# A change to a kernel

A Trainium2 kernel in Tile. Each change is traced through the code before it is run; then its result is given, and at the end why.

## The inputs

From the reference program:

~~~python
D_MODEL = 1024
BATCH = 1
SEQ = 256
DEPTH = 2
N_A_LAYERS = DEPTH // 2
N_B_LAYERS = DEPTH - N_A_LAYERS
RMS_EPS = 1e-6
GATED_NORM_EPS = 1e-5
SSM_EXPAND = 2
SSM_D_INNER = SSM_EXPAND * D_MODEL
SSM_HEAD_DIM = 64
SSM_N_HEADS = SSM_D_INNER // SSM_HEAD_DIM
SSM_N_GROUPS = 8
SSM_D_STATE = 128
SSM_CONV = 4
SSM_CHUNK = 128
SSM_CONV_DIM = SSM_D_INNER + 2 * SSM_N_GROUPS * SSM_D_STATE
SSM_IN_DIM = SSM_D_INNER + SSM_CONV_DIM + SSM_N_HEADS
ATT_PATTERNS = ((128, 1), (512, 4), (2048, 16))
ATT_N_GROUPS = len(ATT_PATTERNS)
ATT_HEAD_DIM = 128
ATT_HEADS_PER_GROUP = 8
ATT_KV_HEADS_PER_GROUP = 2
ATT_Q_DIM = ATT_N_GROUPS * ATT_HEADS_PER_GROUP * ATT_HEAD_DIM
ATT_KV_DIM = ATT_N_GROUPS * ATT_KV_HEADS_PER_GROUP * ATT_HEAD_DIM
ATT_OUT_DIM = ATT_HEADS_PER_GROUP * ATT_HEAD_DIM
ROPE_DIM = ATT_HEAD_DIM // 4
ROPE_THETA = 500000.0
FFN_DIM = 2816
FFN_CONV = 3
kernel_name = 'yoco_mamba2_dilated_attn_hybrid'
~~~

The reference program's inputs, by name, type and shape:

~~~text
x: float32 [1, 256, 1024]
a_norm: float32 [1, 1024]
ssm_w_in: float32 [1, 1024, 6176]
ssm_conv_w: float32 [1, 4, 4096]
ssm_conv_b: float32 [1, 4096]
ssm_dt_bias: float32 [1, 32]
ssm_a_log: float32 [1, 32]
ssm_d: float32 [1, 32]
ssm_norm: float32 [1, 2048]
ssm_w_out: float32 [1, 2048, 1024]
kv_norm: float32 [1024]
w_kv: float32 [1024, 1536]
b_norm: float32 [1, 1024]
att_w_q: float32 [1, 1024, 3072]
att_w_o: float32 [1, 1024, 1024]
ffn_norm: float32 [2, 1024]
ffn_w_up: float32 [2, 1024, 5632]
ffn_conv_w: float32 [2, 3, 5632]
ffn_w_down: float32 [2, 2816, 1024]
final_norm: float32 [1024]
~~~

## The kernel

This version passes the check below.

~~~python
import numpy as np
from contextlib import ExitStack
import concourse.bass as bass
import concourse.tile as tile
from concourse import mybir
F32 = mybir.dt.float32
F32R = mybir.dt.float32r
AF = mybir.ActivationFunctionType
ALU = mybir.AluOpType
T = 256
D = 1024
KT = 8
NH = 32
NG = 8
DI = 2048
FT = 22
FFN = 2816
AH = 8
NEG = -1.0e30
EPS = 1e-6
GEPS = 1e-5
_PRM = [("a_norm", 8), ("kv_norm", 8), ("b_norm", 8), ("ffn_norm0", 8), ("ffn_norm1", 8),
        ("final_norm", 8), ("ssm_norm", 16), ("convw", 128), ("convb", 32),
        ("fconv0", 132), ("fconv1", 132), ("dt_bias", 32), ("a_log", 32), ("dskip", 32)]
_CST = [("ident", 128), ("tri", 128), ("upx", 128), ("mask0", 384), ("mask1", 768),
        ("cos", 256), ("sin", 256)]
def _offsets(spec):
    o, d = 0, {}
    for n, w in spec:
        d[n] = (o, o + w)
        o += w
    return d, o
PRM, NPRM = _offsets(_PRM)
CST, NCST = _offsets(_CST)
def trunk(ctx, tc, a, out):
    nc = tc.nc
    PE, ACT, DVE, POOL, SP = nc.tensor, nc.scalar, nc.vector, nc.gpsimd, nc.sync
    cp = ctx.enter_context(tc.tile_pool(name="consts", bufs=1))
    wp = ctx.enter_context(tc.tile_pool(name="weights", bufs=1))
    act = ctx.enter_context(tc.tile_pool(name="acts", bufs=1))
    wk = ctx.enter_context(tc.tile_pool(name="work", bufs=2))
    ps = ctx.enter_context(tc.tile_pool(name="psum", bufs=1, space=bass.MemoryType.PSUM))
    dr = ctx.enter_context(tc.tile_pool(name="dram", bufs=1, space=bass.MemoryType.DRAM))
    X = act.tile([128, KT, T], F32, name="X")
    for i in range(4):
        SP.dma_start(out=X[:, 2 * i:2 * i + 2, :], in_=a["x"][:, 2 * i:2 * i + 2, :])
    prm = cp.tile([128, NPRM], F32, name="prm")
    SP.dma_start(out=prm, in_=a["prm"])
    cst = cp.tile([128, NCST], F32, name="cst")
    def P(n):
        return prm[:, PRM[n][0]:PRM[n][1]]
    def C(n):
        return cst[:, CST[n][0]:CST[n][1]]
    ident, tri, upx = C("ident"), C("tri"), C("upx")
    ones = cp.tile([128, 128], F32, name="ones")
    DVE.memset(ones, 1.0)
    WB, RB = 5, 3
    def split(raw):
        n = raw.shape[-1]
        wh = wp.tile([128, 1024], F32R, tag="wh", bufs=WB, name="wh")
        ACT.copy(out=wh[:, :n], in_=raw)
        wl = wp.tile([128, 1024], F32R, tag="wl", bufs=WB, name="wl")
        DVE.tensor_tensor(out=wl[:, :n], in0=raw, in1=wh[:, :n].bitcast(F32), op=ALU.subtract)
        return wh, wl
    def load2(src):
        raw = wp.tile([128, 2048], F32, tag="raw", bufs=RB, name="raw")
        n = src.shape[-1]
        SP.dma_start(out=raw[:, :n], in_=src)
        r = []
        for o in range(0, n, 1024):
            r.append(split(raw[:, o:min(o + 1024, n)]))
        return r
    def hi_lo(xh, xl, x, w):
        ACT.activation(out=xh, in_=x, func=AF.Copy, scale=w)
        DVE.scalar_tensor_tensor(out=xl, in0=x, scalar=w, in1=xh.bitcast(F32),
                                 op0=ALU.mult, op1=ALU.subtract)
    class Stream:
        def __init__(self, ws, stats=True):
            self.ws = ws
            self.h = []
            self.l = []
            for i in range(len(ws)):
                self.h.append(act.tile([128, KT, T], F32R, tag=f"xh{i}", name="xh"))
                self.l.append(act.tile([128, KT, T], F32R, tag=f"xl{i}", name="xl"))
            self.acc = act.tile([128, T], F32, tag="sqacc", name="sqacc")
        def add(self, k):
            for i, w in enumerate(self.ws):
                hi_lo(self.h[i][:, k, :], self.l[i][:, k, :], X[:, k, :], P(w)[:, k:k + 1])
            add_sq(self.acc, k)
    def add_sq(acc, k):
        if k == 0:
            ACT.activation(out=acc, in_=X[:, 0, :], func=AF.Square)
        else:
            sq = wk.tile([128, T], F32, tag="sq", name="sq")
            ACT.activation(out=sq, in_=X[:, k, :], func=AF.Square)
            POOL.tensor_tensor(out=acc, in0=acc, in1=sq, op=ALU.add)
    def rstd_of(acc, bc=True):
        ss = ps.tile([128, 512], F32, tag="t3", name="ss")
        for c in range(2):
            PE.matmul(ss[:, c:c + 1], lhsT=acc[:, c * 128:c * 128 + 128], rhs=ones[:, 0:1],
                      start=True, stop=True)
        ms = wk.tile([128, 2], F32, tag="ms", name="ms")
        DVE.tensor_scalar(out=ms, in0=ss[:, 0:2], scalar1=1.0 / D, scalar2=EPS,
                          op0=ALU.mult, op1=ALU.add)
        col = act.tile([128, 2], F32, tag="rcol", bufs=2, name="rcol")
        POOL.tensor_tensor(out=col, in0=ms, in1=nhalf, op=ALU.pow)
        if not bc:
            return col, None
        dg = wk.tile([128, 2, 128], F32, tag="dg", bufs=1, name="dg")
        for c in range(2):
            DVE.tensor_scalar(out=dg[:, c, :], in0=ident, scalar1=col[:, c:c + 1], scalar2=None,
                              op0=ALU.mult)
        pb = ps.tile([128, 512], F32, tag="t3", name="pb")
        PE.matmul(pb[:, :T], lhsT=ones, rhs=dg.rearrange("p c q -> p (c q)"), start=True, stop=True)
        rb = act.tile([128, T], F32, tag="rbc", bufs=2, name="rbc")
        ACT.copy(out=rb, in_=pb[:, :T])
        return col, rb
    nhalf = cp.tile([128, 2], F32, name="nhalf")
    DVE.memset(nhalf, -0.5)
    def mm3(po, wh, wl, xh, xl, start, stop):
        PE.matmul(po, lhsT=wh, rhs=xh, start=start, stop=False)
        PE.matmul(po, lhsT=wh, rhs=xl, start=False, stop=False)
        PE.matmul(po, lhsT=wl, rhs=xh, start=False, stop=stop)
    def tile_a(po, units, xh, xl, nk):
        for k in range(nk):
            wh, wl = units[k // 8]
            c = (k % 8) * 128
            mm3(po, wh[:, c:c + 128], wl[:, c:c + 128], xh[:, k, :], xl[:, k, :], k == 0, k == nk - 1)
    def tile_b(po, units, xh, xl, n, kper):
        for c in range(2):
            t = slice(c * 128, c * 128 + 128)
            for k in range(KT):
                wh, wl = units[k // kper]
                o = (k % kper) * n
                wh, wl = wh[:, o:o + n], wl[:, o:o + n]
                PE.matmul(po[:, c, :], lhsT=xh[:, k, t], rhs=wh, start=k == 0, stop=False)
                PE.matmul(po[:, c, :], lhsT=xl[:, k, t], rhs=wh, start=False, stop=False)
                PE.matmul(po[:, c, :], lhsT=xh[:, k, t], rhs=wl, start=False, stop=k == KT - 1)
    def acc_bank(name="po"):
        return ps.tile([128, 2, T], F32, tag="acc", bufs=3, name=name)
    def conv(dst, u, w, b, taps):
        if b is None:
            ACT.activation(out=dst, in_=u, func=AF.Copy, scale=w[:, taps - 1:taps])
        else:
            ACT.activation(out=dst, in_=u, func=AF.Identity, scale=w[:, taps - 1:taps], bias=b)
        for s in range(1, taps):
            DVE.scalar_tensor_tensor(out=dst[:, s:], in0=u[:, :T - s], scalar=w[:, taps - 1 - s:taps - s],
                                     in1=dst[:, s:], op0=ALU.mult, op1=ALU.add)
    S = Stream(["a_norm"])
    for k in range(KT):
        S.add(k)
    xh, xl = S.h[0], S.l[0]
    u_dt = load2(a["w_dt"])
    SP.dma_start(out=cst, in_=a["cst"])
    col, rb = rstd_of(S.acc)
    rb2 = rb.unsqueeze(1).to_broadcast([128, 2, T])
    pdt = ps.tile([128, 512], F32, tag="t1", name="pdt")
    pdv = pdt[:, :64].rearrange("p (c h) -> p c h", c=2)
    tile_b(pdv, u_dt, xh, xl, 32, 8)
    dts = cp.tile([128, 2, 32], F32, name="dts")
    nea = cp.tile([128, 32], F32, name="nea")
    ACT.activation(out=nea, in_=P("a_log"), func=AF.Exp)
    DVE.tensor_scalar(out=nea, in0=nea, scalar1=-1.0, scalar2=None, op0=ALU.mult)
    dtr = wk.tile([128, 2, 32], F32, tag="dtr", bufs=1, name="dtr")
    for c in range(2):
        DVE.scalar_tensor_tensor(out=dtr[:, c, :], in0=pdv[:, c, :], scalar=col[:, c:c + 1],
                                 in1=P("dt_bias"), op0=ALU.mult, op1=ALU.add)
    e = wk.tile([128, 2, 32], F32, tag="dte", bufs=1, name="dte")
    DVE.scalar_tensor_tensor(out=e, in0=dtr, scalar=-1.0, in1=dtr, op0=ALU.mult, op1=ALU.min)
    ACT.activation(out=e, in_=e, func=AF.Exp)
    zz = wk.tile([128, 2, 32], F32, tag="dtz", bufs=1, name="dtz")
    DVE.tensor_scalar(out=zz, in0=e, scalar1=2.0, scalar2=None, op0=ALU.add)
    DVE.reciprocal(out=zz, in_=zz)
    DVE.tensor_tensor(out=zz, in0=zz, in1=e, op=ALU.mult)
    z2 = wk.tile([128, 2, 32], F32, tag="dtw", bufs=1, name="dtw")
    DVE.tensor_tensor(out=z2, in0=zz, in1=zz, op=ALU.mult)
    pl = wk.tile([128, 2, 32], F32, tag="dtp", bufs=1, name="dtp")
    DVE.tensor_scalar(out=pl, in0=z2, scalar1=1.0 / 17, scalar2=None, op0=ALU.mult)
    for m in (15, 13, 11, 9, 7, 5, 3):
        DVE.scalar_tensor_tensor(out=pl, in0=pl, scalar=1.0 / m, in1=z2, op0=ALU.add, op1=ALU.mult)
    DVE.scalar_tensor_tensor(out=pl, in0=pl, scalar=1.0, in1=zz, op0=ALU.add, op1=ALU.mult)
    DVE.tensor_scalar(out=dtr, in0=dtr, scalar1=0.0, scalar2=None, op0=ALU.max)
    DVE.scalar_tensor_tensor(out=dts, in0=pl, scalar=2.0, in1=dtr, op0=ALU.mult, op1=ALU.add)
    adt = wk.tile([128, 2, 32], F32, tag="adt", bufs=1, name="adt")
    DVE.tensor_tensor(out=adt, in0=dts, in1=nea.unsqueeze(1).to_broadcast([128, 2, 32]), op=ALU.mult)
    adf = adt.rearrange("p c h -> p (c h)")
    pac = ps.tile([128, 512], F32, tag="t2", name="pac")
    PE.matmul(pac[:, 0:64], lhsT=tri, rhs=adf, start=True, stop=True)
    PE.matmul(pac[:, 64:96], lhsT=upx, rhs=adt[:, 0, :], start=True, stop=True)
    acs = cp.tile([128, 96], F32, name="acs")
    DVE.tensor_copy(out=acs, in_=pac[:, 0:96])
    par = ps.tile([128, 512], F32, tag="t1", name="par")
    for c in range(2):
        PE.matmul(par[0:32, c * 128:c * 128 + 128], lhsT=adt[:, c, :], rhs=tri, start=True, stop=True)
    acr = wk.tile([32, 384], F32, tag="acr", bufs=1, name="acr")
    DVE.tensor_copy(out=acr[:, :T], in_=par[0:32, :T])
    DVE.tensor_copy(out=acr[:, T:], in_=par[0:32, 128:T])
    rows = dr.tile([32, 384], F32, name="rows")
    SP.dma_start(out=rows, in_=acr)
    gm = cp.tile([128, 384], F32, name="gm")
    DVE.tensor_copy(out=gm[:, 0:128], in_=tri)
    DVE.memset(gm[:, 128:256], 1.0)
    DVE.tensor_copy(out=gm[:, 256:384], in_=tri)
    dec = []
    def decay(g):
        d = act.tile([128, 4, 384], F32, tag=f"dec{g}", name="dec")
        SP.dma_start(out=d.rearrange("p h t -> p (h t)"),
                     in_=rows[4 * g:4 * g + 4, :].rearrange("h t -> (h t)").unsqueeze(0)
                     .to_broadcast([128, 4 * 384]))
        for j in range(4):
            h = 4 * g + j
            for b, (o, op) in enumerate(((h, ALU.subtract), (64 + h, ALU.add), (32 + h, ALU.subtract))):
                blk = d[:, j, 128 * b:128 * b + 128]
                DVE.tensor_scalar(out=blk, in0=blk, scalar1=acs[:, o:o + 1], scalar2=0.0,
                                  op0=op, op1=ALU.min)
        ACT.activation(out=d, in_=d, func=AF.Exp)
        dec.append(d)
    for g in range(NG):
        decay(g)
    ynh, ynl = [], []
    def inproj(g):
        st = {}
        bufs = {}
        for nm in ("bc", "xs"):
            po = acc_bank()
            us = load2(a["w_bc" if nm == "bc" else "w_xs"][g])
            for i in range(2):
                tile_a(po[:, i, :], [us[i]], xh, xl, KT)
            u = wk.tile([128, 2, T], F32, tag="C", name="u")
            DVE.tensor_tensor(out=u, in0=po, in1=rb2, op=ALU.mult)
            cv = wk.tile([128, 2, T], F32, tag="cv" + nm, name="cv")
            for i in range(2):
                ti = (16 + g + 8 * i) if nm == "bc" else 2 * g + i
                conv(cv[:, i, :], u[:, i, :], P("convw")[:, 4 * ti:4 * ti + 4],
                     P("convb")[:, ti:ti + 1], 4)
            ACT.activation(out=cv, in_=cv, func=AF.Silu)
            st[nm] = cv
        po = acc_bank()
        us = load2(a["w_z"][g])
        tile_b(po, us, xh, xl, 256, 4)
        zs = wk.tile([128, 2, T], F32, tag="zs", name="zs")
        for c in range(2):
            ACT.activation(out=zs[:, c, :], in_=po[:, c, :], func=AF.Silu, scale=col[:, c:c + 1])
        st["z"] = zs
        return st
    def ssd(g, st):
        d = dec[g]
        bt, ct = st["bc"][:, 0, :], st["bc"][:, 1, :]
        pg = ps.tile([128, 512], F32, tag="t3", name="pg")
        PE.matmul(pg[:, 0:256], lhsT=bt[:, 0:128], rhs=ct, start=True, stop=True)
        PE.matmul(pg[:, 256:384], lhsT=bt[:, 128:256], rhs=ct[:, 128:256], start=True, stop=True)
        gs = wk.tile([128, 384], F32, tag="gs", name="gs")
        DVE.tensor_tensor(out=gs, in0=pg[:, :384], in1=gm, op=ALU.mult)
        DVE.tensor_tensor(out=d, in0=d, in1=gs.unsqueeze(1).to_broadcast([128, 4, 384]), op=ALU.mult)
        px = ps.tile([128, 2, T], F32, tag="t1", name="px")
        for c in range(2):
            for i in range(2):
                PE.transpose(px[:, c, i * 128:i * 128 + 128], st["xs"][:, i, c * 128:c * 128 + 128], ident)
        pxv = px.rearrange("p c (h f) -> p c h f", f=64)
        xdt = wk.tile([128, 2, T], F32, tag="B", bufs=3, name="xdt")
        DVE.tensor_tensor(out=xdt.rearrange("p c (h f) -> p c h f", f=64), in0=pxv,
                          in1=dts[:, :, 4 * g:4 * g + 4].unsqueeze(3).to_broadcast([128, 2, 4, 64]),
                          op=ALU.mult)
        y1 = wk.tile([128, 2, T], F32, tag="B", bufs=3, name="y1")
        DVE.tensor_tensor(out=y1.rearrange("p c (h f) -> p c h f", f=64), in0=pxv,
                          in1=P("dskip")[:, 4 * g:4 * g + 4].unsqueeze(1).unsqueeze(3)
                          .to_broadcast([128, 2, 4, 64]), op=ALU.mult)
        py = ps.tile([128, 2, T], F32, tag="t2", name="py")
        for j in range(4):
            f = slice(64 * j, 64 * j + 64)
            PE.matmul(py[:, 0, f], lhsT=d[:, j, 0:128], rhs=xdt[:, 0, f], start=True, stop=True)
        for j in range(4):
            f = slice(64 * j, 64 * j + 64)
            PE.matmul(py[:, 1, f], lhsT=d[:, j, 128:256], rhs=xdt[:, 0, f], start=True, stop=False)
            PE.matmul(py[:, 1, f], lhsT=d[:, j, 256:384], rhs=xdt[:, 1, f], start=False, stop=True)
        DVE.tensor_tensor(out=y1, in0=py, in1=y1, op=ALU.add)
        y2 = wk.tile([128, 2, T], F32, tag="B", bufs=3, name="y2")
        DVE.tensor_tensor(out=y2, in0=y1, in1=st["z"], op=ALU.mult)
        sm = wk.tile([128, 2], F32, tag="sm", name="sm")
        for c in range(2):
            ACT.activation(out=y1[:, c, :], in_=y2[:, c, :], func=AF.Square, accum_out=sm[:, c:c + 1])
        DVE.tensor_scalar(out=sm, in0=sm, scalar1=1.0 / 256, scalar2=GEPS, op0=ALU.mult, op1=ALU.add)
        rs = wk.tile([128, 2], F32, tag="rs", name="rs")
        POOL.tensor_tensor(out=rs, in0=sm, in1=nhalf, op=ALU.pow)
        for c in range(2):
            DVE.tensor_scalar(out=y2[:, c, :], in0=y2[:, c, :], scalar1=rs[:, c:c + 1], scalar2=None,
                              op0=ALU.mult)
        pt = ps.tile([128, 2, T], F32, tag="s1", name="pt")
        for i in range(2):
            for c in range(2):
                PE.transpose(pt[:, i, c * 128:c * 128 + 128], y2[:, c, i * 128:i * 128 + 128], ident)
        yy = act.tile([128, 4, T], F32R, tag=f"dec{g}", name="yy")
        yh, yl = yy[:, 0:2, :], yy[:, 2:4, :]
        for i in range(2):
            hi_lo(yh[:, i, :], yl[:, i, :], pt[:, i, :], P("ssm_norm")[:, 2 * g + i:2 * g + i + 1])
        ynh.append(yh)
        ynl.append(yl)
    prev = None
    for g in range(NG):
        st = inproj(g)
        if prev is not None:
            ssd(g - 1, prev)
        prev = st
    ssd(NG - 1, prev)
    def residual(po, n, S):
        DVE.tensor_tensor(out=X[:, n, :], in0=po, in1=X[:, n, :], op=ALU.add)
        if S is not None:
            S.add(n)
    S = Stream(["ffn_norm0"])
    for n in range(KT):
        us = load2(a["w_out"][n])
        po = acc_bank()
        for k in range(16):
            wh, wl = us[k // 8]
            c = (k % 8) * 128
            mm3(po[:, 0, :], wh[:, c:c + 128], wl[:, c:c + 128], ynh[k // 2][:, k % 2, :],
                ynl[k // 2][:, k % 2, :], k == 0, k == 15)
        residual(po[:, 0, :], n, S)
    def ffn(L, S, nxt):
        xh, xl = S.h[0], S.l[0]
        col, rb = rstd_of(S.acc)
        rb2 = rb.unsqueeze(1).to_broadcast([128, 2, T])
        gh, gl = [], []
        cw = P(f"fconv{L}")
        for j in range(FT):
            us = load2(a[f"w_up{L}"][j])
            po = acc_bank()
            for i in range(2):
                tile_a(po[:, i, :], [us[i]], xh, xl, KT)
            u = wk.tile([128, 2, T], F32, tag="C", name="u")
            DVE.tensor_tensor(out=u, in0=po, in1=rb2, op=ALU.mult)
            cv = wk.tile([128, 2, T], F32, tag="cvbc", name="cv")
            for i in range(2):
                ti = j + FT * i
                conv(cv[:, i, :], u[:, i, :], cw[:, 3 * ti:3 * ti + 3], None, 3)
            ACT.activation(out=cv[:, 0, :], in_=cv[:, 0, :], func=AF.Silu)
            gf = wk.tile([128, T], F32, tag="gf", name="gf")
            DVE.tensor_tensor(out=gf, in0=cv[:, 0, :], in1=cv[:, 1, :], op=ALU.mult)
            q, r = divmod(j, 3)
            if r == 0:
                gp = act.tile([128, 6, T], F32R, tag=f"dec{q}", name="gp")
            ACT.copy(out=gp[:, 2 * r, :], in_=gf)
            DVE.tensor_tensor(out=gp[:, 2 * r + 1, :], in0=gf, in1=gp[:, 2 * r, :].bitcast(F32),
                              op=ALU.subtract)
            gh.append(gp[:, 2 * r, :])
            gl.append(gp[:, 2 * r + 1, :])
        for n in range(KT):
            us = load2(a[f"w_down{L}"][n][:, 0:2048]) + load2(a[f"w_down{L}"][n][:, 2048:])
            po = acc_bank()
            for k in range(FT):
                wh, wl = us[k // 8]
                c = (k % 8) * 128
                mm3(po[:, 0, :], wh[:, c:c + 128], wl[:, c:c + 128], gh[k], gl[k], k == 0, k == FT - 1)
            residual(po[:, 0, :], n, nxt)
            if nxt is None:
                add_sq(facc, n)
    SA = Stream(["kv_norm", "b_norm"])
    ffn(0, S, SA)
    col, rb = rstd_of(SA.acc)
    rb2 = rb.unsqueeze(1).to_broadcast([128, 2, T])
    xh, xl = SA.h[0], SA.l[0]
    rot = list(range(16, 32)) + list(range(0, 16))
    mask0, mask1 = C("mask0"), C("mask1")
    cos, sin = C("cos")[0:32, :], C("sin")[0:32, :]
    def rope(t, sh, n):
        POOL.tensor_tensor(out=sh, in0=sh, in1=sin.unsqueeze(1).to_broadcast([32, n, T]), op=ALU.mult)
        POOL.tensor_tensor(out=t[0:32], in0=t[0:32], in1=cos.unsqueeze(1).to_broadcast([32, n, T]),
                           op=ALU.mult)
        POOL.tensor_tensor(out=t[0:32], in0=t[0:32], in1=sh, op=ALU.add)
    KTt = act.tile([128, 6, T], F32, tag="dec0", name="KTt")
    for p in range(3):
        us = load2(a["w_k"][p])
        po = acc_bank()
        for i in range(2):
            tile_a(po[:, i, :], [us[i]], xh, xl, KT)
        kt = KTt[:, 2 * p:2 * p + 2, :]
        DVE.tensor_tensor(out=kt, in0=po, in1=rb2, op=ALU.mult)
        sh = wk.tile([32, 2, T], F32, tag="cvxs", name="shk")
        DVE.stream_shuffle(out=sh, in_=kt[0:32], mask=rot)
        rope(kt, sh, 2)
    V = act.tile([128, 2, 768], F32, tag="dec1", name="V")
    for p in range(3):
        us = load2(a["w_v"][p])
        po = acc_bank()
        tile_b(po, us, xh, xl, 256, 4)
        for c in range(2):
            ACT.activation(out=V[:, c, 256 * p:256 * p + 256], in_=po[:, c, :], func=AF.Copy,
                           scale=col[:, c:c + 1])
    sc = act.tile([128, 2], F32, tag="sc", name="sc")
    DVE.tensor_scalar(out=sc, in0=col, scalar1=float(128 ** -0.5), scalar2=None, op0=ALU.mult)
    nsc = act.tile([128, 2], F32, tag="nsc", name="nsc")
    DVE.tensor_scalar(out=nsc, in0=sc, scalar1=-1.0, scalar2=None, op0=ALU.mult)
    xh, xl = SA.h[1], SA.l[1]
    OH, OL = [], []
    for i in range(2):
        OH.append(act.tile([128, 4, T], F32R, tag=f"dec{2 + i}", name="OH"))
        OL.append(act.tile([128, 4, T], F32R, tag=f"dec{4 + i}", name="OL"))
    def qproj(h):
        q = wk.tile([128, 3, T], F32, tag="C", name="q")
        sh = wk.tile([32, 3, T], F32, tag="B", bufs=3, name="shq")
        us = load2(a["w_q"][h][:, 0:2048]) + load2(a["w_q"][h][:, 2048:])
        po = acc_bank()
        for i in range(2):
            tile_a(po[:, i, :], [us[i]], xh, xl, KT)
        ACT.copy(out=q[:, 0:2, :], in_=po)
        po = acc_bank()
        tile_a(po[:, 0, :], [us[2]], xh, xl, KT)
        ACT.copy(out=q[:, 2, :], in_=po[:, 0, :])
        DVE.stream_shuffle(out=sh, in_=q[0:32], mask=rot)
        rope(q, sh, 3)
        return q
    def attn(h, q):
        kv = h // 4
        s0 = ps.tile([128, 512], F32, tag="t1", name="s0")
        s1 = ps.tile([128, 1024], F32, tag="s1", name="s1")
        for g in range(3):
            kt = KTt[:, 2 * g + kv, :]
            PE.matmul(s0[:, g * 128:g * 128 + 128], lhsT=q[:, g, 0:128], rhs=kt[:, 0:128],
                      start=True, stop=True)
        for g in range(3):
            kt = KTt[:, 2 * g + kv, :]
            PE.matmul(s1[:, g * 256:g * 256 + 256], lhsT=q[:, g, 128:256], rhs=kt, start=True, stop=True)
        pr = []
        for c, (s, m, n) in enumerate(((s0, mask0, 384), (s1, mask1, 768))):
            pm = wk.tile([128, n], F32, tag=("gs", "B")[c], bufs=2 + c, name="pm")
            mx = wk.tile([128, 1], F32, tag=f"mx{c}", name="mx")
            DVE.tensor_tensor_reduce(out=pm, in0=s[:, :n], in1=m, scale=1.0, scalar=-3.0e38,
                                     op0=ALU.add, op1=ALU.max, accum_out=mx)
            nb = wk.tile([128, 1], F32, tag=f"nb{c}", name="nb")
            DVE.tensor_tensor(out=nb, in0=mx, in1=nsc[:, c:c + 1], op=ALU.mult)
            dn = wk.tile([128, 1], F32, tag=f"dn{c}", name="dn")
            ACT.activation(out=pm, in_=pm, func=AF.Exp, scale=sc[:, c:c + 1], bias=nb, accum_out=dn)
            DVE.reciprocal(out=dn, in_=dn)
            DVE.tensor_scalar(out=pm, in0=pm, scalar1=dn, scalar2=None, op0=ALU.mult)
            pr.append(pm)
        op = ps.tile([128, 512], F32, tag="t3", name="op")
        pts = []
        for g in range(3):
            pt = ps.tile([128, 512], F32, tag="t2", name="ptr")
            PE.transpose(pt[:, 0:128], pr[0][:, g * 128:g * 128 + 128], ident)
            for b in range(2):
                PE.transpose(pt[:, 128 + b * 128:256 + b * 128],
                             pr[1][:, g * 256 + b * 128:g * 256 + b * 128 + 128], ident)
            pts_ = wk.tile([128, 384], F32, tag="cvbc", name="pts")
            (ACT.copy if g == 1 else DVE.tensor_copy)(out=pts_, in_=pt[:, :384])
            pts.append(pts_)
            vc = slice((2 * g + kv) * 128, (2 * g + kv) * 128 + 128)
            PE.matmul(op[:, 0:256], lhsT=V[:, 0, vc], rhs=pts_[:, 0:256], start=g == 0, stop=False,
                      skip_group_check=True)
            PE.matmul(op[:, 128:256], lhsT=V[:, 1, vc], rhs=pts_[:, 256:384], start=False, stop=g == 2,
                      skip_group_check=True)
        oh, ol = OH[kv][:, h % 4, :], OL[kv][:, h % 4, :]
        ACT.copy(out=oh, in_=op[:, :T])
        DVE.tensor_tensor(out=ol, in0=op[:, :T], in1=oh.bitcast(F32), op=ALU.subtract)
    prev = None
    for h in range(AH):
        q = qproj(h)
        if prev is not None:
            attn(h - 1, prev)
        prev = q
    attn(AH - 1, prev)
    S = Stream(["ffn_norm1"])
    for p in range(4):
        us = load2(a["w_o"][p])
        for i in range(2):
            po = acc_bank()
            for k in range(AH):
                c = slice(k * 128, k * 128 + 128)
                mm3(po[:, 0, :], us[i][0][:, c], us[i][1][:, c], OH[k // 4][:, k % 4, :],
                    OL[k // 4][:, k % 4, :], k == 0, k == AH - 1)
            residual(po[:, 0, :], 2 * p + i, S)
    facc = act.tile([128, T], F32, tag="sqacc", name="facc")
    ffn(1, S, None)
    col, rb = rstd_of(facc)
    for k in range(KT):
        DVE.scalar_tensor_tensor(out=X[:, k, :], in0=X[:, k, :], scalar=P("final_norm")[:, k:k + 1],
                                 in1=rb, op0=ALU.mult, op1=ALU.mult)
        if k % 2:
            SP.dma_start(out=out[:, k - 1:k + 1, :], in_=X[:, k - 1:k + 1, :])
def _tiles(w, kt):
    n = w.shape[1] // 128
    return np.ascontiguousarray(w.reshape(kt, 128, n, 128).transpose(2, 1, 0, 3)).reshape(n, 128, kt * 128)
def _pairs(a, b):
    return np.ascontiguousarray(np.stack([a, b], axis=2)).reshape(a.shape[0], 128, -1)
def _chunks(w, n):
    c = w.shape[1] // n
    return np.ascontiguousarray(w.reshape(KT, 128, c, n).transpose(2, 1, 0, 3)).reshape(c, 128, KT * n)
def _cols(v):
    return v.reshape(-1, 128).T
def _constants():
    c = np.zeros((128, NCST), np.float32)
    def put(n, v):
        c[:v.shape[0], CST[n][0]:CST[n][1]] = v
    i = np.arange(128)
    put("ident", np.eye(128, dtype=np.float32))
    put("tri", (i[:, None] <= i[None, :]).astype(np.float32))
    put("upx", (i[:, None] > i[None, :]).astype(np.float32))
    q, k = np.arange(T)[:, None], np.arange(T)[None, :]
    ms = []
    for win, dil in ((128, 1), (512, 4), (2048, 16)):
        ok = (k <= q) & (q - k <= win) & ((q - k) % dil == 0)
        ms.append(np.where(ok, 0.0, NEG).astype(np.float32))
    put("mask0", np.concatenate([m[:128, :128] for m in ms], axis=1))
    put("mask1", np.concatenate([m[128:, :] for m in ms], axis=1))
    inv = np.power(np.float32(500000.0), -np.arange(0, 32, 2, dtype=np.float32) / np.float32(32))
    ang = (np.arange(T, dtype=np.float32)[None, :] * inv[:, None].astype(np.float32)).astype(np.float32)
    cs, sn = np.cos(ang).astype(np.float32), np.sin(ang).astype(np.float32)
    put("cos", np.concatenate([cs, cs], axis=0))
    put("sin", np.concatenate([-sn, sn], axis=0))
    return c
def _layout(i):
    f = {n: np.asarray(v) for n, v in i.items()}
    w = f["ssm_w_in"][0]
    xs, b, c = _tiles(w[:, 2048:4096], KT), _tiles(w[:, 4096:5120], KT), _tiles(w[:, 5120:6144], KT)
    r = {"x": np.ascontiguousarray(f["x"][0].T.reshape(KT, 128, T).transpose(1, 0, 2)),
         "w_dt": _chunks(w[:, 6144:], 32)[0],
         "w_bc": _pairs(b, c), "w_xs": _pairs(xs[0::2], xs[1::2]), "w_z": _chunks(w[:, :2048], 256),
         "w_out": _tiles(f["ssm_w_out"][0], 16)}
    for L in range(2):
        up = _tiles(f["ffn_w_up"][L], KT)
        r[f"w_up{L}"] = _pairs(up[:FT], up[FT:])
        r[f"w_down{L}"] = _tiles(f["ffn_w_down"][L], FT)
    kt = _tiles(f["w_kv"][:, :768], KT)
    r["w_k"] = _pairs(kt[0::2], kt[1::2])
    r["w_v"] = _chunks(f["w_kv"][:, 768:], 256)
    q = _tiles(f["att_w_q"][0], KT).reshape(3, AH, 128, KT * 128)
    r["w_q"] = np.ascontiguousarray(q.transpose(1, 2, 0, 3)).reshape(AH, 128, 3 * KT * 128)
    o = _tiles(f["att_w_o"][0], KT)
    r["w_o"] = _pairs(o[0::2], o[1::2])
    p = np.zeros((128, NPRM), np.float32)
    def put(n, v):
        p[:, PRM[n][0]:PRM[n][1]] = v
    put("a_norm", _cols(f["a_norm"][0]))
    put("kv_norm", _cols(f["kv_norm"]))
    put("b_norm", _cols(f["b_norm"][0]))
    put("final_norm", _cols(f["final_norm"]))
    put("ssm_norm", _cols(f["ssm_norm"][0]))
    put("convw", f["ssm_conv_w"][0].reshape(4, 32, 128).transpose(2, 1, 0).reshape(128, 128))
    put("convb", _cols(f["ssm_conv_b"][0]))
    for L in range(2):
        put(f"ffn_norm{L}", _cols(f["ffn_norm"][L]))
        put(f"fconv{L}", f["ffn_conv_w"][L].reshape(3, 44, 128).transpose(2, 1, 0).reshape(128, 132))
    put("dt_bias", np.broadcast_to(f["ssm_dt_bias"][0][None, :], (128, NH)))
    put("a_log", np.broadcast_to(f["ssm_a_log"][0][None, :], (128, NH)))
    put("dskip", np.broadcast_to(f["ssm_d"][0][None, :], (128, NH)))
    r["prm"] = p
    r["cst"] = _constants()
    return r
def kernel(**inputs):
    import concourse.bacc as bacc
    from concourse.bass_utils import run_bass_kernel_spmd
    arrays = _layout(inputs)
    nc = bacc.Bacc("TRN2", target_bir_lowering=False, num_devices=1)
    aps = {n: nc.dram_tensor(n, v.shape, mybir.dt.from_np(v.dtype), kind="ExternalInput").ap()
           for n, v in arrays.items()}
    out = nc.dram_tensor("out", (128, KT, T), F32, kind="ExternalOutput").ap()
    with tile.TileContext(nc) as tc, ExitStack() as ctx:
        trunk(ctx, tc, aps, out)
    r = run_bass_kernel_spmd(nc, [arrays], core_ids=[0])
    o = np.asarray(r.results[0]["out"])
    return np.ascontiguousarray(o.transpose(1, 0, 2).reshape(D, T).T).reshape(1, T, D)
~~~

## The check

Each version is built for the chip and then run in the instruction-level simulator with its race detector on. The run must end, and the outputs must be finite and agree with the reference within bounds. A version can fail by a data race, a semaphore race, a deadlock, NaN or inf, wrong values, a read of memory that it has not written, or a refusal by the build. The simulator fills memory that was never written with NaN and refuses most reads of bytes that still belong to an earlier tile. Tile gives a tile its slot at its first write; tiles of one tag take their slots in the order in which the code first writes them, while other ready work may be reordered; a deadlock over slots is found when the kernel is built.

## Change 1, to the kernel above

~~~diff
--- before.py
+++ after.py
@@ -20,10 +20,12 @@
 EPS = 1e-6
 GEPS = 1e-5
 _PRM = [("a_norm", 8), ("kv_norm", 8), ("b_norm", 8), ("ffn_norm0", 8), ("ffn_norm1", 8),
-        ("final_norm", 8), ("ssm_norm", 16), ("convw", 128), ("convb", 32),
-        ("fconv0", 132), ("fconv1", 132), ("dt_bias", 32), ("a_log", 32), ("dskip", 32)]
+        ("final_norm", 8), ("ssm_norm", 16), ("dt_bias", 32), ("a_log", 32), ("dskip", 32),
+        ("convw", 128), ("convb", 32), ("fconv0", 132), ("fconv1", 132)]
+NPRM0 = 160
 _CST = [("ident", 128), ("tri", 128), ("upx", 128), ("mask0", 384), ("mask1", 768),
         ("cos", 256), ("sin", 256)]
+NCST0 = 384
 def _offsets(spec):
     o, d = 0, {}
     for n, w in spec:
@@ -42,11 +44,15 @@
     ps = ctx.enter_context(tc.tile_pool(name="psum", bufs=1, space=bass.MemoryType.PSUM))
     dr = ctx.enter_context(tc.tile_pool(name="dram", bufs=1, space=bass.MemoryType.DRAM))
     X = act.tile([128, KT, T], F32, name="X")
+    prm = cp.tile([128, NPRM], F32, name="prm")
+    cst = cp.tile([128, NCST], F32, name="cst")
+    wdt = act.tile([128, KT, 32], F32, tag="wdt", name="wdt")
     for i in range(4):
         SP.dma_start(out=X[:, 2 * i:2 * i + 2, :], in_=a["x"][:, 2 * i:2 * i + 2, :])
-    prm = cp.tile([128, NPRM], F32, name="prm")
-    SP.dma_start(out=prm, in_=a["prm"])
-    cst = cp.tile([128, NCST], F32, name="cst")
+        if i == 0:
+            SP.dma_start(out=prm[:, :NPRM0], in_=a["prm"][:, :NPRM0])
+    SP.dma_start(out=wdt.rearrange("p k h -> p (k h)"), in_=a["w_dt"])
+    SP.dma_start(out=cst[:, :NCST0], in_=a["cst"][:, :NCST0])
     def P(n):
         return prm[:, PRM[n][0]:PRM[n][1]]
     def C(n):
@@ -96,9 +102,11 @@
             POOL.tensor_tensor(out=acc, in0=acc, in1=sq, op=ALU.add)
     def rstd_of(acc, bc=True):
         ss = ps.tile([128, 512], F32, tag="t3", name="ss")
-        for c in range(2):
-            PE.matmul(ss[:, c:c + 1], lhsT=acc[:, c * 128:c * 128 + 128], rhs=ones[:, 0:1],
-                      start=True, stop=True)
+        n = acc.shape[1] // T
+        for c in range(2):
+            for i in range(n):
+                PE.matmul(ss[:, c:c + 1], lhsT=acc[:, i * T + c * 128:i * T + c * 128 + 128],
+                          rhs=ones[:, 0:1], start=i == 0, stop=i == n - 1)
         ms = wk.tile([128, 2], F32, tag="ms", name="ms")
         DVE.tensor_scalar(out=ms, in0=ss[:, 0:2], scalar1=1.0 / D, scalar2=EPS,
                           op0=ALU.mult, op1=ALU.add)
@@ -146,176 +154,243 @@
         for s in range(1, taps):
             DVE.scalar_tensor_tensor(out=dst[:, s:], in0=u[:, :T - s], scalar=w[:, taps - 1 - s:taps - s],
                                      in1=dst[:, s:], op0=ALU.mult, op1=ALU.add)
-    S = Stream(["a_norm"])
+    xh = act.tile([128, KT, T], F32R, tag="xh0", name="xh")
+    xl = act.tile([128, KT, T], F32R, tag="xl0", name="xl")
+    wdn = act.tile([128, KT, 32], F32, tag="wdn", name="wdn")
+    DVE.tensor_tensor(out=wdn, in0=wdt, in1=P("a_norm").unsqueeze(2).to_broadcast([128, KT, 32]),
+                      op=ALU.mult)
+    sqa = act.tile([128, 2 * T], F32, tag="sqa", name="sqa")
+    for i in range(4):
+        xc = X[:, 2 * i:2 * i + 2, :].rearrange("p k t -> p (k t)")
+        for k in (2 * i, 2 * i + 1):
+            hi_lo(xh[:, k, :], xl[:, k, :], X[:, k, :], P("a_norm")[:, k:k + 1])
+        if i == 0:
+            ACT.activation(out=sqa, in_=xc, func=AF.Square)
+        else:
+            sq = wk.tile([128, 2 * T], F32, tag="zs", name="sq2")
+            if i == 1:
+                ACT.activation(out=sq, in_=xc, func=AF.Square)
+            else:
+                DVE.tensor_tensor(out=sq, in0=xc, in1=xc, op=ALU.mult)
+            DVE.tensor_tensor(out=sqa, in0=sqa, in1=sq, op=ALU.add)
+    pdt = ps.tile([128, 512], F32, tag="t1", name="pdt")
     for k in range(KT):
-        S.add(k)
-    xh, xl = S.h[0], S.l[0]
-    u_dt = load2(a["w_dt"])
-    SP.dma_start(out=cst, in_=a["cst"])
-    col, rb = rstd_of(S.acc)
+        PE.matmul(pdt[0:32, :T], lhsT=wdn[:, k, :], rhs=X[:, k, :], start=k == 0, stop=k == KT - 1)
+    dtT = wk.tile([32, T], F32, tag="dtT", bufs=1, name="dtT")
+    DVE.tensor_copy(out=dtT, in_=pdt[0:32, :T])
+    col, rb = rstd_of(sqa)
     rb2 = rb.unsqueeze(1).to_broadcast([128, 2, T])
-    pdt = ps.tile([128, 512], F32, tag="t1", name="pdt")
-    pdv = pdt[:, :64].rearrange("p (c h) -> p c h", c=2)
-    tile_b(pdv, u_dt, xh, xl, 32, 8)
+    pdq = ps.tile([128, 512], F32, tag="t2", name="pdq")
+    for c in range(2):
+        PE.transpose(pdq[:, 32 * c:32 * c + 32], dtT[:, 128 * c:128 * c + 128], ident[0:32, 0:32])
+    def small(n):
+        return wk.tile([128, 2, 32], F32, tag=n, bufs=1, name=n)
     dts = cp.tile([128, 2, 32], F32, name="dts")
-    nea = cp.tile([128, 32], F32, name="nea")
+    nea, dtr, e, zz, z2, pl, adt = (small(n) for n in ("nea", "dtr", "dte", "dtz", "dtw", "dtp", "adt"))
+    nea = nea[:, 0, :]
     ACT.activation(out=nea, in_=P("a_log"), func=AF.Exp)
     DVE.tensor_scalar(out=nea, in0=nea, scalar1=-1.0, scalar2=None, op0=ALU.mult)
-    dtr = wk.tile([128, 2, 32], F32, tag="dtr", bufs=1, name="dtr")
     for c in range(2):
-        DVE.scalar_tensor_tensor(out=dtr[:, c, :], in0=pdv[:, c, :], scalar=col[:, c:c + 1],
+        DVE.scalar_tensor_tensor(out=dtr[:, c, :], in0=pdq[:, 32 * c:32 * c + 32], scalar=col[:, c:c + 1],
                                  in1=P("dt_bias"), op0=ALU.mult, op1=ALU.add)
-    e = wk.tile([128, 2, 32], F32, tag="dte", bufs=1, name="dte")
     DVE.scalar_tensor_tensor(out=e, in0=dtr, scalar=-1.0, in1=dtr, op0=ALU.mult, op1=ALU.min)
     ACT.activation(out=e, in_=e, func=AF.Exp)
-    zz = wk.tile([128, 2, 32], F32, tag="dtz", bufs=1, name="dtz")
     DVE.tensor_scalar(out=zz, in0=e, scalar1=2.0, scalar2=None, op0=ALU.add)
     DVE.reciprocal(out=zz, in_=zz)
     DVE.tensor_tensor(out=zz, in0=zz, in1=e, op=ALU.mult)
-    z2 = wk.tile([128, 2, 32], F32, tag="dtw", bufs=1, name="dtw")
     DVE.tensor_tensor(out=z2, in0=zz, in1=zz, op=ALU.mult)
-    pl = wk.tile([128, 2, 32], F32, tag="dtp", bufs=1, name="dtp")
     DVE.tensor_scalar(out=pl, in0=z2, scalar1=1.0 / 17, scalar2=None, op0=ALU.mult)
     for m in (15, 13, 11, 9, 7, 5, 3):
         DVE.scalar_tensor_tensor(out=pl, in0=pl, scalar=1.0 / m, in1=z2, op0=ALU.add, op1=ALU.mult)
     DVE.scalar_tensor_tensor(out=pl, in0=pl, scalar=1.0, in1=zz, op0=ALU.add, op1=ALU.mult)
     DVE.tensor_scalar(out=dtr, in0=dtr, scalar1=0.0, scalar2=None, op0=ALU.max)
     DVE.scalar_tensor_tensor(out=dts, in0=pl, scalar=2.0, in1=dtr, op0=ALU.mult, op1=ALU.add)
-    adt = wk.tile([128, 2, 32], F32, tag="adt", bufs=1, name="adt")
     DVE.tensor_tensor(out=adt, in0=dts, in1=nea.unsqueeze(1).to_broadcast([128, 2, 32]), op=ALU.mult)
-    adf = adt.rearrange("p c h -> p (c h)")
     pac = ps.tile([128, 512], F32, tag="t2", name="pac")
-    PE.matmul(pac[:, 0:64], lhsT=tri, rhs=adf, start=True, stop=True)
+    PE.matmul(pac[:, 0:64], lhsT=tri, rhs=adt.rearrange("p c h -> p (c h)"), start=True, stop=True)
     PE.matmul(pac[:, 64:96], lhsT=upx, rhs=adt[:, 0, :], start=True, stop=True)
     acs = cp.tile([128, 96], F32, name="acs")
     DVE.tensor_copy(out=acs, in_=pac[:, 0:96])
     par = ps.tile([128, 512], F32, tag="t1", name="par")
     for c in range(2):
         PE.matmul(par[0:32, c * 128:c * 128 + 128], lhsT=adt[:, c, :], rhs=tri, start=True, stop=True)
-    acr = wk.tile([32, 384], F32, tag="acr", bufs=1, name="acr")
-    DVE.tensor_copy(out=acr[:, :T], in_=par[0:32, :T])
-    DVE.tensor_copy(out=acr[:, T:], in_=par[0:32, 128:T])
-    rows = dr.tile([32, 384], F32, name="rows")
+    acr = wk.tile([32, T], F32, tag="acr", bufs=1, name="acr")
+    DVE.tensor_copy(out=acr, in_=par[0:32, :T])
+    rows = dr.tile([32, T], F32, name="rows")
     SP.dma_start(out=rows, in_=acr)
-    gm = cp.tile([128, 384], F32, name="gm")
-    DVE.tensor_copy(out=gm[:, 0:128], in_=tri)
-    DVE.memset(gm[:, 128:256], 1.0)
-    DVE.tensor_copy(out=gm[:, 256:384], in_=tri)
+    SP.dma_start(out=prm[:, NPRM0:], in_=a["prm"][:, NPRM0:])
+    ea = cp.tile([128, 64], F32, name="ea")
+    last = [ACT.activation(out=ea, in_=acs[:, 32:96], func=AF.Exp)]
+    def seq(kind, **kw):
+        with tc.issue_after(last[0].ins):
+            last[0] = ACT.activation(**kw)
     dec = []
     def decay(g):
-        d = act.tile([128, 4, 384], F32, tag=f"dec{g}", name="dec")
-        SP.dma_start(out=d.rearrange("p h t -> p (h t)"),
+        d = act.tile([128, 4, 2, 128], F32, tag=f"dec{g}", name="dec")
+        SP.dma_start(out=d.rearrange("p h c t -> p (h c t)"),
                      in_=rows[4 * g:4 * g + 4, :].rearrange("h t -> (h t)").unsqueeze(0)
-                     .to_broadcast([128, 4 * 384]))
+                     .to_broadcast([128, 4 * T]))
         for j in range(4):
-            h = 4 * g + j
-            for b, (o, op) in enumerate(((h, ALU.subtract), (64 + h, ALU.add), (32 + h, ALU.subtract))):
-                blk = d[:, j, 128 * b:128 * b + 128]
-                DVE.tensor_scalar(out=blk, in0=blk, scalar1=acs[:, o:o + 1], scalar2=0.0,
-                                  op0=op, op1=ALU.min)
-        ACT.activation(out=d, in_=d, func=AF.Exp)
+            for c in range(2):
+                o = 32 * c + 4 * g + j
+                DVE.tensor_scalar(out=d[:, j, c, :], in0=d[:, j, c, :], scalar1=acs[:, o:o + 1],
+                                  scalar2=0.0, op0=ALU.subtract, op1=ALU.min)
+        seq("exp", out=d, in_=d, func=AF.Exp)
         dec.append(d)
-    for g in range(NG):
-        decay(g)
-    ynh, ynl = [], []
-    def inproj(g):
-        st = {}
-        bufs = {}
-        for nm in ("bc", "xs"):
-            po = acc_bank()
-            us = load2(a["w_bc" if nm == "bc" else "w_xs"][g])
-            for i in range(2):
-                tile_a(po[:, i, :], [us[i]], xh, xl, KT)
+    yy = []
+    xn = [(xh, xl)]
+    def normed():
+        h = act.tile([128, KT, T], F32R, tag="xh1", name="xnh")
+        l = act.tile([128, KT, T], F32R, tag="xl1", name="xnl")
+        for k in range(KT):
+            t = wk.tile([128, T], F32, tag="sq", name="xnt")
+            DVE.scalar_tensor_tensor(out=t, in0=X[:, k, :], scalar=P("a_norm")[:, k:k + 1], in1=rb,
+                                     op0=ALU.mult, op1=ALU.mult)
+            ACT.copy(out=h[:, k, :], in_=t)
+            POOL.tensor_tensor(out=l[:, k, :], in0=t, in1=h[:, k, :].bitcast(F32), op=ALU.subtract)
+        xn.append((h, l))
+    def conv_part(g, nm, st):
+        xh, xl = xn[min(g, 1)]
+        po = acc_bank()
+        us = load2(a["w_" + nm][g])
+        for i in range(2):
+            tile_a(po[:, i, :], [us[i]], xh, xl, KT)
+        u = po
+        if g == 0:
             u = wk.tile([128, 2, T], F32, tag="C", name="u")
             DVE.tensor_tensor(out=u, in0=po, in1=rb2, op=ALU.mult)
-            cv = wk.tile([128, 2, T], F32, tag="cv" + nm, name="cv")
-            for i in range(2):
-                ti = (16 + g + 8 * i) if nm == "bc" else 2 * g + i
-                conv(cv[:, i, :], u[:, i, :], P("convw")[:, 4 * ti:4 * ti + 4],
-                     P("convb")[:, ti:ti + 1], 4)
-            ACT.activation(out=cv, in_=cv, func=AF.Silu)
-            st[nm] = cv
+        cv = wk.tile([128, 2, T], F32, tag="cv" + nm, name="cv")
+        for i in range(2):
+            ti = (16 + g + 8 * i) if nm == "bc" else 2 * g + i
+            conv(cv[:, i, :], u[:, i, :], P("convw")[:, 4 * ti:4 * ti + 4],
+                 P("convb")[:, ti:ti + 1], 4)
+        seq("silu", out=cv, in_=cv, func=AF.Silu)
+        st[nm] = cv
+    def z_part(g, st):
+        xh, xl = xn[min(g, 1)]
         po = acc_bank()
         us = load2(a["w_z"][g])
         tile_b(po, us, xh, xl, 256, 4)
         zs = wk.tile([128, 2, T], F32, tag="zs", name="zs")
-        for c in range(2):
-            ACT.activation(out=zs[:, c, :], in_=po[:, c, :], func=AF.Silu, scale=col[:, c:c + 1])
+        if g == 0:
+            for c in range(2):
+                seq("silu", out=zs[:, c, :], in_=po[:, c, :], func=AF.Silu, scale=col[:, c:c + 1])
+        else:
+            seq("silu", out=zs, in_=po, func=AF.Silu)
         st["z"] = zs
-        return st
-    def ssd(g, st):
+    def ssd_a(g, st):
         d = dec[g]
         bt, ct = st["bc"][:, 0, :], st["bc"][:, 1, :]
         pg = ps.tile([128, 512], F32, tag="t3", name="pg")
         PE.matmul(pg[:, 0:256], lhsT=bt[:, 0:128], rhs=ct, start=True, stop=True)
         PE.matmul(pg[:, 256:384], lhsT=bt[:, 128:256], rhs=ct[:, 128:256], start=True, stop=True)
-        gs = wk.tile([128, 384], F32, tag="gs", name="gs")
-        DVE.tensor_tensor(out=gs, in0=pg[:, :384], in1=gm, op=ALU.mult)
-        DVE.tensor_tensor(out=d, in0=d, in1=gs.unsqueeze(1).to_broadcast([128, 4, 384]), op=ALU.mult)
+        gs = wk.tile([128, 3, 128], F32, tag="gs", name="gs")
+        pgv = pg[:, :384].rearrange("p (b t) -> p b t", b=3)
+        DVE.tensor_tensor(out=gs[:, 0:2, :], in0=pgv[:, 0::2, :],
+                          in1=tri.unsqueeze(1).to_broadcast([128, 2, 128]), op=ALU.mult)
+        ACT.copy(out=gs[:, 2, :], in_=pgv[:, 1, :])
+        POOL.tensor_tensor(out=d, in0=d, in1=gs[:, 0:2, :].unsqueeze(1).to_broadcast([128, 4, 2, 128]),
+                           op=ALU.mult)
+        st["gs"] = gs
+    def hd(ap):
+        return ap.rearrange("p c (h f) -> p c h f", f=64)
+    def ssd_b(g, st):
         px = ps.tile([128, 2, T], F32, tag="t1", name="px")
         for c in range(2):
             for i in range(2):
                 PE.transpose(px[:, c, i * 128:i * 128 + 128], st["xs"][:, i, c * 128:c * 128 + 128], ident)
-        pxv = px.rearrange("p c (h f) -> p c h f", f=64)
-        xdt = wk.tile([128, 2, T], F32, tag="B", bufs=3, name="xdt")
-        DVE.tensor_tensor(out=xdt.rearrange("p c (h f) -> p c h f", f=64), in0=pxv,
-                          in1=dts[:, :, 4 * g:4 * g + 4].unsqueeze(3).to_broadcast([128, 2, 4, 64]),
+        h4 = slice(4 * g, 4 * g + 4)
+        xdt = wk.tile([128, 3, T], F32, tag="B", bufs=3, name="xdt")
+        DVE.tensor_tensor(out=hd(xdt[:, 0:2, :]), in0=hd(px),
+                          in1=dts[:, :, h4].unsqueeze(3).to_broadcast([128, 2, 4, 64]), op=ALU.mult)
+        xd = wk.tile([128, 2, T], F32, tag="B", bufs=3, name="xd")
+        DVE.tensor_tensor(out=hd(xd), in0=hd(px),
+                          in1=P("dskip")[:, h4].unsqueeze(1).unsqueeze(3).to_broadcast([128, 2, 4, 64]),
                           op=ALU.mult)
-        y1 = wk.tile([128, 2, T], F32, tag="B", bufs=3, name="y1")
-        DVE.tensor_tensor(out=y1.rearrange("p c (h f) -> p c h f", f=64), in0=pxv,
-                          in1=P("dskip")[:, 4 * g:4 * g + 4].unsqueeze(1).unsqueeze(3)
-                          .to_broadcast([128, 2, 4, 64]), op=ALU.mult)
+        POOL.tensor_tensor(out=hd(xdt[:, 2:3, :]), in0=hd(xdt[:, 0:1, :]),
+                           in1=ea[:, 32 + 4 * g:36 + 4 * g].unsqueeze(1).unsqueeze(3)
+                           .to_broadcast([128, 1, 4, 64]), op=ALU.mult)
+        st["xdt"], st["xd"] = xdt, xd
+    def ssd_c(g, st):
+        d, xdt, xd, gs = dec[g], st["xdt"], st["xd"], st["gs"]
+        s1 = ps.tile([128, 1024], F32, tag="s1", name="s1")
+        po = s1[:, 512:768]
+        PE.matmul(po, lhsT=gs[:, 2, :], rhs=xdt[:, 2, :], start=True, stop=True)
         py = ps.tile([128, 2, T], F32, tag="t2", name="py")
-        for j in range(4):
-            f = slice(64 * j, 64 * j + 64)
-            PE.matmul(py[:, 0, f], lhsT=d[:, j, 0:128], rhs=xdt[:, 0, f], start=True, stop=True)
-        for j in range(4):
-            f = slice(64 * j, 64 * j + 64)
-            PE.matmul(py[:, 1, f], lhsT=d[:, j, 128:256], rhs=xdt[:, 0, f], start=True, stop=False)
-            PE.matmul(py[:, 1, f], lhsT=d[:, j, 256:384], rhs=xdt[:, 1, f], start=False, stop=True)
-        DVE.tensor_tensor(out=y1, in0=py, in1=y1, op=ALU.add)
+        for c in range(2):
+            for j in range(4):
+                f = slice(64 * j, 64 * j + 64)
+                PE.matmul(py[:, c, f], lhsT=d[:, j, c, :], rhs=xdt[:, c, f], start=True, stop=True)
         y2 = wk.tile([128, 2, T], F32, tag="B", bufs=3, name="y2")
-        DVE.tensor_tensor(out=y2, in0=y1, in1=st["z"], op=ALU.mult)
+        DVE.tensor_tensor(out=hd(y2[:, 1:2, :]), in0=hd(po.unsqueeze(1)),
+                          in1=ea[:, 4 * g:4 * g + 4].unsqueeze(1).unsqueeze(3).to_broadcast([128, 1, 4, 64]),
+                          op=ALU.mult)
+        POOL.tensor_tensor(out=xd[:, 1, :], in0=xd[:, 1, :], in1=y2[:, 1, :], op=ALU.add)
+        DVE.tensor_tensor(out=xd, in0=py, in1=xd, op=ALU.add)
+        POOL.tensor_tensor(out=y2, in0=xd, in1=st["z"], op=ALU.mult)
         sm = wk.tile([128, 2], F32, tag="sm", name="sm")
         for c in range(2):
-            ACT.activation(out=y1[:, c, :], in_=y2[:, c, :], func=AF.Square, accum_out=sm[:, c:c + 1])
+            ACT.activation(out=xd[:, c, :], in_=y2[:, c, :], func=AF.Square, accum_out=sm[:, c:c + 1])
         DVE.tensor_scalar(out=sm, in0=sm, scalar1=1.0 / 256, scalar2=GEPS, op0=ALU.mult, op1=ALU.add)
         rs = wk.tile([128, 2], F32, tag="rs", name="rs")
         POOL.tensor_tensor(out=rs, in0=sm, in1=nhalf, op=ALU.pow)
         for c in range(2):
-            DVE.tensor_scalar(out=y2[:, c, :], in0=y2[:, c, :], scalar1=rs[:, c:c + 1], scalar2=None,
-                              op0=ALU.mult)
-        pt = ps.tile([128, 2, T], F32, tag="s1", name="pt")
+            ACT.activation(out=y2[:, c, :], in_=y2[:, c, :], func=AF.Copy, scale=rs[:, c:c + 1])
+        st["y2"], st["pt"] = y2, s1[:, 0:512].rearrange("p (i t) -> p i t", i=2)
+    def ssd_d(g, st):
+        y2, pt = st["y2"], st["pt"]
         for i in range(2):
             for c in range(2):
                 PE.transpose(pt[:, i, c * 128:c * 128 + 128], y2[:, c, i * 128:i * 128 + 128], ident)
-        yy = act.tile([128, 4, T], F32R, tag=f"dec{g}", name="yy")
-        yh, yl = yy[:, 0:2, :], yy[:, 2:4, :]
+        y = act.tile([128, 4, T], F32R, tag=f"dec{g}", name="yy")
         for i in range(2):
-            hi_lo(yh[:, i, :], yl[:, i, :], pt[:, i, :], P("ssm_norm")[:, 2 * g + i:2 * g + i + 1])
-        ynh.append(yh)
-        ynl.append(yl)
-    prev = None
+            hi_lo(y[:, i, :], y[:, 2 + i, :], pt[:, i, :], P("ssm_norm")[:, 2 * g + i:2 * g + i + 1])
+        yy.append(y)
+    decay(0)
+    decay(1)
+    sts = [{} for _ in range(NG)]
     for g in range(NG):
-        st = inproj(g)
-        if prev is not None:
-            ssd(g - 1, prev)
-        prev = st
-    ssd(NG - 1, prev)
+        conv_part(g, "bc", sts[g])
+        if g:
+            ssd_c(g - 1, sts[g - 1])
+        conv_part(g, "xs", sts[g])
+        ssd_a(g, sts[g])
+        if g:
+            ssd_d(g - 1, sts[g - 1])
+        if g == 0:
+            normed()
+        z_part(g, sts[g])
+        ssd_b(g, sts[g])
+        for i in {0: (2, 3), 2: (4, 5), 4: (6, 7)}.get(g, ()):
+            decay(i)
+    ssd_c(NG - 1, sts[NG - 1])
     def residual(po, n, S):
         DVE.tensor_tensor(out=X[:, n, :], in0=po, in1=X[:, n, :], op=ALU.add)
         if S is not None:
             S.add(n)
     S = Stream(["ffn_norm0"])
-    for n in range(KT):
-        us = load2(a["w_out"][n])
-        po = acc_bank()
-        for k in range(16):
+    def out_mm(po, us, ks):
+        for k in ks:
             wh, wl = us[k // 8]
             c = (k % 8) * 128
-            mm3(po[:, 0, :], wh[:, c:c + 128], wl[:, c:c + 128], ynh[k // 2][:, k % 2, :],
-                ynl[k // 2][:, k % 2, :], k == 0, k == 15)
+            y = yy[k // 2]
+            mm3(po[:, 0, :], wh[:, c:c + 128], wl[:, c:c + 128], y[:, k % 2, :], y[:, 2 + k % 2, :],
+                k == 0, k == 15)
+    early = []
+    for n in range(2):
+        us, po = load2(a["w_out"][n]), acc_bank()
+        out_mm(po, us, range(14))
+        early.append((us, po))
+    ssd_d(NG - 1, sts[NG - 1])
+    for n in range(KT):
+        if n < 2:
+            us, po = early[n]
+            out_mm(po, us, (14, 15))
+        else:
+            us, po = load2(a["w_out"][n]), acc_bank()
+            out_mm(po, us, range(16))
         residual(po[:, 0, :], n, S)
+    SP.dma_start(out=cst[:, NCST0:], in_=a["cst"][:, NCST0:])
     def ffn(L, S, nxt):
         xh, xl = S.h[0], S.l[0]
         col, rb = rstd_of(S.acc)
~~~

### Trace

1. Hunks in order.
   - `_PRM` is reordered, with `NPRM0 = 160` and `NCST0 = 384`.
   - `prm`, `cst` and `X` are loaded in pieces. A new tile `wdt` appears (act).
   - `rstd_of` accepts an accumulator of width n·T (bank `t3`).
   - The first Stream becomes explicit `xh`/`xl`, with new `wdn`, `sqa` and `sq2` (tag `zs`). dt is computed transposed through `pdt` (`t1`), `dtT` and `pdq` (`t2`).
   - `small()` gives seven bufs=1 tiles. `acr` and `rows` shrink, `gm` goes and `ea` comes.
   - `seq` orders activations. `dec` is 4x2x128. `normed` fills `xh1`/`xl1`.
   - `ssd` is split into a, b, c and d, with `s1` shared by `po` and `pt`.
   - The output projection starts two groups early. The mask and rope constants load late.

2. Do the split loads cover what is read? The six eight-wide norms give 48, `ssm_norm` brings 64, and three blocks of 32 bring 160. `convw` therefore starts at 160, which is where `prm[:, NPRM0:]` starts. `ident`, `tri` and `upx` end at 384. The masks, cos and sin are read only after `SP.dma_start(out=cst[:, NCST0:], ...)`. Host packing goes by name, so the reorder is harmless.

3. dt path. `wdn` is w_dt times a_norm per k. The eight matmuls write `pdt[0:32, :T]`, one group in one bank. Two transposes use `ident[0:32, 0:32]` against 32 input partitions and put tokens on partitions. `col` then applies rstd. `_chunks` lays w_dt out as (k h), matching `wdt`. The result equals the old one algebraically.

4. `rstd_of(sqa)`: the width is 512, so n = 2. Column c=0 runs start then stop before c=1 begins. The groups in the `t3` bank are sequential, so a later clear of the written bits loses nothing already finished.

5. Is the decay factoring right? `acs` holds c0, c1 and suffix sums in thirds. `ea` is the exponential of columns 32 to 95, so `ea[:, 4g]` is exp of the chunk-1 prefix and `ea[:, 32+4g]` is exp of the chunk-0 suffix. `xdt[:, 2]` is weighted by the suffix, `gs[:, 2]` is the unmasked cross block, and `po` rows are weighted by the prefix. This is the old middle block factored. The diagonals use blocks 0 and 2 through `pgv[:, 0::2, :]` times `tri`. Correct.

6. Engine legality. POOL reads `t`, `h`, `d`, `gs`, `xdt`, `xd`, `y2`, `zs` and `ea`, all in SBUF, so the Trainium skill's PSUM bar for GpSimd is respected. Each DVE instruction has at most one PSUM input: `pgv` with `tri`, `px` with `dts`, `po` with `ea`, `py` with `xd`. Group 1 onward feeds `po` to `conv` as `u`, again the only PSUM input.

7. Slot order. Tag `B`, three slots: xdt0, xd0, y2_0, xdt1. The slot of xdt0 is last read in `ssd_c(0)`, issued before `ssd_b(1)`. Middle trip g=4: `ssd_c(3)` and `ssd_d(3)` precede `ssd_b(4)`. Last: `ssd_c(7)` follows `ssd_b(7)`, and `ssd_d(7)` follows the early projections. `s1` is first written in `ssd_c(g)` and finished in `ssd_d(g)`, before `ssd_c(g+1)`. Early projections hold at most four of five `wh` slots and two of three `acc` banks; the n=0 tail waits on `ssd_d(7)`, and that needs none of them. No cycle shows. The `seq` edges follow code order on one engine.

8. PSUM banks: `acc` 3, `t1`, `t2` and `t3` one each, `s1` two. Eight, as before.

9. SBUF per partition: is there still room? Tags are sized to their largest tile, and small ones pad to 32 B.
   - New: `wdt` 1024, `wdn` 1024, `sqa` 2048, `dtT` 1024, `ea` 256, `nea` in wk 256. Total 5632.
   - Gone: `gm` 1536, the old `nea` 128, and 512 of `acr`. Total 2176.
   - Net growth is 3456. The smaller `dec` saves nothing, since the `gp` tiles of `ffn` keep all eight tags at 6144.

10. The full sum after the change.
   - consts: prm 2336, cst 8192, ones 512, nhalf 32, dts 256, acs 384, ea 256. That is 11968.
   - weights: wh 20480, wl 20480, raw 24576. That is 65536.
   - acts: X 8192, xh0/xl0/xh1/xl1 32768, sqacc 1024, rcol 64, rbc 2048, dec 49152, sc and nsc 64, wdt 1024, wdn 1024, sqa 2048. That is 97408.
   - work: sq 2048, ms 64, dg 1024, C 6144, cvbc 4096, cvxs 4096, zs 4096, gs 3072, B 9216, sm and rs 128, gf 2048, the six mx/nb/dn tags 384, dtT 1024, seven small tiles 1792, acr 1024. That is 40256.
   - Total 215168 bytes.

11. Against the limit. The Trainium skill's SBUF page gives 224 KiB active less 16 KiB of descriptor scratch, about 208 KiB, that is 212992 bytes. The earlier kernel's total is 215168 − 3456 = 211712, inside by 1280, which agrees with its passing. The new total exceeds the limit by 2176. Could a pool have closed earlier? All are entered on `ctx.enter_context` in `trunk` and stay open to the end, and `wdt`, `wdn` and `sqa` have tags of their own that nothing later shares. The overrun stands, unless the real reserve is smaller than 16 KiB.

12. Weighing. Dataflow, slot order, PSUM and arithmetic all close. The one fault found is space: the sum passes the stated usable size by about 2 KiB, and it would be met at build, before any run. The doubt is the word "about" in the limit. The forecast is a refusal for lack of SBUF.

Verdict before the run: the build refuses it (chance of passing: 33 in 100).

### Result

The version was refused by the build.

~~~text
ValueError: Not enough space for pool "work" with 39.3125 kb per partition, max_allocated=0 in MemoryType.SB. There was 37.03125 kb per partition left
  Pool allocated at kernel.py:43
  line 632, in kernel: with tile.TileContext(nc) as tc, ExitStack() as ctx:
~~~

## Trying a fix

Steps 9 to 11 found this fault. Pool "work" needs 39.3125 KiB, step 10's 40256 bytes, and 37.03125 KiB is left, so 2336 bytes must go. `sqa` and `wdn`, dead after the dt path, can borrow the oversized `dec7` and `dec6` slots, freeing 3072.

~~~diff
--- before.py
+++ after.py
@@ -157,8 +157,8 @@
     xh = act.tile([128, KT, T], F32R, tag="xh0", name="xh")
     xl = act.tile([128, KT, T], F32R, tag="xl0", name="xl")
-    wdn = act.tile([128, KT, 32], F32, tag="wdn", name="wdn")
+    wdn = act.tile([128, KT, 32], F32, tag="dec6", name="wdn")
     DVE.tensor_tensor(out=wdn, in0=wdt, in1=P("a_norm").unsqueeze(2).to_broadcast([128, KT, 32]),
                       op=ALU.mult)
-    sqa = act.tile([128, 2 * T], F32, tag="sqa", name="sqa")
+    sqa = act.tile([128, 2 * T], F32, tag="dec7", name="sqa")
     for i in range(4):
         xc = X[:, 2 * i:2 * i + 2, :].rearrange("p k t -> p (k t)")
~~~

Dropping two tags removes 1024 + 2048 bytes against 2336 missing, leaving 736. The `dec` tags stay at 6144 because of `gp`. `decay(6)` and `decay(7)` first write their slots after g=4, long after the last reads of `wdn` and `sqa`, so no slot cycle arises. The remaining risk is a second fault hidden by the refusal, such as in the `seq` edges or the POOL writes of F32R tiles; the traced dataflow shows none. Chance of passing: 82 in 100.

The patched version passed the check.

The run confirms that the patched version fits, runs and agrees with the reference in the simulator; it was not run on a chip. The patch cures the fault and keeps every part of the change. In exchange, the first writes in `decay(6)` and `decay(7)` wait for the last reads of `wdn` and `sqa`. By the code, `wdt` could have gone under another late `dec` tag in the same way. Neither retagged line was tested alone.

## Why change 1 failed

The rule comes from the code and the message: the pools stay open together, and every tag keeps its own slots, sized to its largest tile times bufs, for the whole kernel. A tile that is dead after setup still costs its bytes when its tag is its own. Before the change, w_dt passed through the shared slots of `load2` and the squares used `sqacc`, so setup needed little space of its own.

On a chip. The build refuses this version, so no program exists and nothing reaches a chip.

The trace in hindsight. Steps 9 to 11 decided it, and the cause was the real one.

Step 11 is false in its margins: "inside by 1280" and "exceeds the limit by 2176". By the message the space is 174912 + 37920 = 212832 bytes, so the earlier kernel had 1120 spare and the failing version is 2336 over. The 160 bytes between 212832 and 212992 are not itemised in the message; the Trainium skill's SBUF page gives the usable size as about 208 KiB, a rounded figure.

The refusal settles the doubt whether the reserve might be smaller than 16 KiB. It did not test the dataflow, slot-order or PSUM steps; the passing run of the patched version bears out their outcome in the simulator.

To carry over. When a change gives short-lived setup tiles their own tags in a kernel already near full SBUF, add up every open pool in bytes, tag by tag at its largest tile times bufs, and count no saving from a tile that shrinks while another tile keeps its tag large.
